# A change to a kernel

A Trainium2 kernel in Tile. Each change is traced through the code before it is run; then its result is given, and at the end why.

## The inputs

From the reference program:

~~~python
D_MODEL = 2048
BATCH = 1
SEQ = 512
DEPTH = 1
N_MIXERS = 4
HEAD_DIM = 64
N_HEADS = D_MODEL // HEAD_DIM
N_KV_HEADS = N_HEADS // 4
GQA_GROUP = N_HEADS // N_KV_HEADS
WINDOW = 128
Q_BLOCK = 128
DIFF_HEADS = D_MODEL // (2 * HEAD_DIM)
DIFF_V_DIM = 2 * HEAD_DIM
HGRN_HEAD_DIM = 128
HGRN_HEADS = D_MODEL // HGRN_HEAD_DIM
HGRN_CHUNK = 64
IDX_HEADS = 16
IDX_DIM = 64
TOPK_MAX = 256
D_FF = 5632
CONV_WIDTH = 3
NUM_BUCKETS = 32
MAX_DISTANCE = 128
RMS_EPS = 1e-6
N_SWA = len(range(0, DEPTH, N_MIXERS))
N_DIFF = len(range(1, DEPTH, N_MIXERS))
N_HGRN = len(range(2, DEPTH, N_MIXERS))
N_DSA = len(range(3, DEPTH, N_MIXERS))
SWA_SPLITS = (N_HEADS * HEAD_DIM, N_KV_HEADS * HEAD_DIM, N_KV_HEADS * HEAD_DIM)
SWA_IN = sum(SWA_SPLITS)
DIFF_SPLITS = (DIFF_HEADS * 2 * HEAD_DIM, DIFF_HEADS * 2 * HEAD_DIM, DIFF_HEADS * DIFF_V_DIM)
DIFF_IN = sum(DIFF_SPLITS)
HGRN_IN = 4 * HGRN_HEADS * HGRN_HEAD_DIM
DSA_IN = sum(DSA_SPLITS)
_drawn_inputs = setup_inputs
def setup_inputs(seed: int = 0) -> dict:
    key = jax.random.key(seed)
    ks = jax.random.split(key, 20)
    f32 = jnp.float32
    def dense(k, shape, fan_in):
        return jax.random.normal(k, shape, f32) * fan_in ** -0.5
    return {
        'x': jax.random.normal(ks[0], (BATCH, SEQ, D_MODEL), f32),
        'rel_bias_table': 0.3 * jax.random.normal(ks[1], (NUM_BUCKETS, N_HEADS), f32),
        'hgrn_lb_logits': 0.5 * jax.random.normal(ks[2], (DEPTH, HGRN_HEADS * HGRN_HEAD_DIM), f32),
        'norm_g': 1.0 + 0.02 * jax.random.normal(ks[3], (DEPTH, 4, D_MODEL), f32),
        'ffn_w_up': dense(ks[4], (DEPTH, D_MODEL, 2 * D_FF), D_MODEL),
        'ffn_conv': dense(ks[5], (DEPTH, CONV_WIDTH, 2 * D_FF), CONV_WIDTH),
        'ffn_w_down': dense(ks[6], (DEPTH, D_FF, D_MODEL), D_FF),
        'swa_w_in': dense(ks[7], (N_SWA, D_MODEL, SWA_IN), D_MODEL),
        'swa_w_out': dense(ks[8], (N_SWA, N_HEADS * HEAD_DIM, D_MODEL), N_HEADS * HEAD_DIM),
        'swa_sinks': 0.5 * jax.random.normal(ks[9], (N_SWA, N_HEADS), f32),
        'diff_w_in': dense(ks[10], (N_DIFF, D_MODEL, DIFF_IN), D_MODEL),
        'diff_w_out': dense(ks[11], (N_DIFF, DIFF_HEADS * DIFF_V_DIM, D_MODEL), DIFF_HEADS * DIFF_V_DIM),
        'diff_lambda': 0.1 * jax.random.normal(ks[12], (N_DIFF, 4, HEAD_DIM), f32),
        'diff_subln_g': 1.0 + 0.02 * jax.random.normal(ks[13], (N_DIFF, DIFF_V_DIM), f32),
        'hgrn_w_in': dense(ks[14], (N_HGRN, D_MODEL, HGRN_IN), D_MODEL),
        'hgrn_w_out': dense(ks[15], (N_HGRN, HGRN_HEADS * HGRN_HEAD_DIM, D_MODEL), HGRN_HEADS * HGRN_HEAD_DIM),
        'hgrn_norm_g': 1.0 + 0.02 * jax.random.normal(ks[16], (N_HGRN, HGRN_HEAD_DIM), f32),
        'dsa_w_in': dense(ks[17], (N_DSA, D_MODEL, DSA_IN), D_MODEL),
        'dsa_w_out': dense(ks[18], (N_DSA, N_HEADS * HEAD_DIM, D_MODEL), N_HEADS * HEAD_DIM),
    }
def setup_inputs(seed=0):
    import zlib
    import numpy as np
    out = dict(_drawn_inputs(seed))
    spreads = {}
    factors = {'swa_sinks': 4.139}
    for name, (base, spread) in spreads.items():
        noise = np.random.default_rng([zlib.crc32(name.encode()), seed]).standard_normal(out[name].shape)
        drawn = base * np.exp(spread * noise) if base else spread * noise
        out[name] = __import__('jax').numpy.asarray(drawn.astype(out[name].dtype))
    for name, factor in factors.items():
        out[name] = (out[name] * factor).astype(out[name].dtype)
    return out
~~~

## The kernel

This version passes the check below.

~~~python
import math
from contextlib import ExitStack
import numpy as np
import concourse.bass as bass
import concourse.tile as tile
from concourse import mybir
from concourse._compat import with_exitstack
from concourse.masks import make_identity
F32 = mybir.dt.float32
F32R = mybir.dt.float32r
AF = mybir.ActivationFunctionType
ALU = mybir.AluOpType
PSUM = bass.MemoryType.PSUM
DRAM = bass.MemoryType.DRAM
P = 128
D = 2048
S = 512
NT = S // P
KT = D // P
DFF = 5632
NF = DFF // P
HD = 64
NH = 32
NKV = 8
WIN = 128
NBUCK = 32
EPS = 1e-6
MASKED = -1.0e30
QH = P // 2
WK = P + QH
BLEN = 2 * P
NP = NF // 2
HALF = S // 2
GB = 4
@with_exitstack
def trunk(ctx, tc, xT, x, grow, table, onehot, masked, sinks, conv,
          wkv, wq, wo, wup, wdn, out):
    nc = tc.nc
    pool = lambda name, bufs, **kw: tc.tile_pool(name=name, bufs=bufs, **kw)
    const = ctx.enter_context(pool("const", 1))
    wraw = ctx.enter_context(pool("wraw", 2))
    wsp = ctx.enter_context(pool("wsp", 5))
    ps = ctx.enter_context(pool("ps", 1, space=PSUM))
    dr = ctx.enter_context(pool("dr", 1, space=DRAM))
    acts = ctx.enter_context(ExitStack())
    act = acts.enter_context(pool("act", 1))
    more = acts.enter_context(ExitStack())
    ring = {"slots": [wsp] * 5 + [more.enter_context(pool("wsp2", 3))] * 3, "next": 0}
    def bank(i):
        return ps.tile([P, 512], F32, name=f"b{i}", bufs=1)
    ah = act.tile([P, NT, KT, P], F32R, name="ah")
    al = act.tile([P, NT, KT, P], F32R, name="al")
    def split(hi, lo, src):
        nc.scalar.activation(hi, src, AF.Copy)
        nc.vector.tensor_tensor(lo, src, hi.bitcast(F32), ALU.subtract)
    def halves():
        p = ring["slots"][ring["next"] % len(ring["slots"])]
        ring["next"] += 1
        return p.tile([P, 1024], F32R, name="wh"), p.tile([P, 1024], F32R, name="wl")
    def ring_of(*slots):
        ring["slots"], ring["next"] = [p for p, n in slots for _ in range(n)], 0
    def weights(dram, u):
        raw = wraw.tile([P, 1024], F32, name="raw")
        nc.sync.dma_start(raw, dram[u])
        hi, lo = halves()
        split(hi, lo, raw)
        return hi, lo
    def mm(o, l, r, start, stop, more=False):
        tc.keep_in_program_order(nc.tensor.matmul(o, l, r, start=start, stop=stop, skip_group_check=more))
    def flip(o, src):
        tc.keep_in_program_order(nc.tensor.transpose(o, src, ident))
    def prod(o, lhs, rhs, start, stop, more=False):
        (lh, ll), (rh, rl) = lhs, rhs
        mm(o, lh, rh, start, False, more)
        mm(o, lh, rl, False, False, more)
        mm(o, ll, rh, False, stop, more)
    def cols(w, k):
        return tuple(t[:, k * P:(k + 1) * P] for t in w)
    def wide(w, k):
        return tuple(t[:, k * 512:(k + 1) * 512] for t in w)
    def moving(kt, t0=0, t1=NT):
        return ah[:, t0:t1, kt, :], al[:, t0:t1, kt, :]
    def station(b, kt):
        return ah[:, b, kt, :], al[:, b, kt, :]
    def project(o, dram, u0):
        o3 = o.rearrange("p (a b) -> p a b", a=NT)
        for u in range(2):
            w = weights(dram, u0 + u)
            for k in range(8):
                kt = u * 8 + k
                prod(o3, cols(w, k), moving(kt), kt == 0, kt == KT - 1)
                yield
    def rstd(r, ss, n, work):
        v = work.tile([P, 4], F32, name="rs")
        nc.vector.tensor_scalar(v[:, 0:1], ss, 1.0 / n, EPS, ALU.mult, ALU.add)
        nc.scalar.activation(v[:, 1:2], v[:, 0:1], AF.Sqrt)
        nc.vector.reciprocal(v[:, 2:3], v[:, 1:2])
        nc.vector.scalar_tensor_tensor(v[:, 3:4], v[:, 2:3], v[:, 0:1], v[:, 2:3], ALU.mult, ALU.mult)
        nc.vector.tensor_scalar(v[:, 3:4], v[:, 3:4], -0.5, 1.5, ALU.mult, ALU.add)
        nc.vector.tensor_tensor(r, v[:, 2:3], v[:, 3:4], ALU.mult)
    ident = const.tile([P, P], F32, name="ident")
    make_identity(nc, ident)
    sink = const.tile([P, NKV, 2], F32, name="sink")
    cw = const.tile([P, 2 * NF, 3], F32, name="cw")
    od = dr.tile([3, 2, P, NT, 512], F32, name="od")
    ed = dr.tile([NH, BLEN], F32, name="ed")
    rd = dr.tile([NT, P], F32, name="rd")
    x2d = dr.tile([NT, P, D], F32, name="x2d")
    hd = dr.tile([2, 2, P, NP, HALF], F32, name="hd")
    td = dr.tile([NP, P, 4, 1024], F32, name="td")
    def in_turn(o, i):
        tc.keep_in_program_order(nc.sync.dma_start(o, i))
    def weight_sums(kp, sums, paced=False):
        t = [sums.tile([P, 1024], F32, name="ts") for _ in range(4)]
        for q in (0, 2, 1, 3):
            (in_turn if paced else nc.gpsimd.dma_start)(t[q], wdn[4 * kp + q])
        yield
        for q, o in ((2, 0), (0, 1), (1, 2), (3, 1)):
            nc.vector.tensor_tensor(t[q], t[q], t[o], ALU.add)
            nc.gpsimd.dma_start(td[kp, :, q, :], t[q])
            yield
    def queue_sums(kp, sums):
        t = [sums.tile([P, 1024], F32, name="ts") for _ in range(4)]
        for q in (2, 0, 1, 3):
            in_turn(t[q], wdn[4 * kp + q])
        def add(q, o):
            nc.gpsimd.dma_start(t[q], o, accum_op=ALU.add)
        def store(q):
            nc.gpsimd.dma_start(td[kp, :, q, :], t[q])
        add(2, wdn[4 * kp])
        add(0, wdn[4 * kp + 1])
        store(2)
        add(1, t[2])
        store(0)
        add(3, t[1])
        store(1)
        store(3)
    def step(g, n=1):
        for _ in range(n):
            next(g, None)
    with ExitStack() as att:
        one = att.enter_context(pool("one", 1))
        rc = one.tile([P, NT], F32, name="rc")
        rb = one.tile([P, S], F32, name="rb")
        vs = one.tile([P, NT, NKV, P], F32R, name="vs")
        kn = one.tile([P, 4, S], F32, name="kn")
        hot = one.tile([P, 2 * BLEN + NH], F32, name="hot")
        oh, mk, tb = hot[:NBUCK, :BLEN], hot[:NH, BLEN:2 * BLEN], hot[:NBUCK, 2 * BLEN:]
        pts = [one.tile([P, 2, 2, 2 * P], F32, name=f"pt{i}") for i in range(2)]
        with ExitStack() as ph:
            pa = ph.enter_context(pool("pa", 3))
            zero = pa.tile([P, S], F32, name="zero", bufs=1)
            nc.vector.memset(zero, 0.0)
            for _ in range(2):
                mm(bank(7), zero[:, :P], zero, True, True)
            nc.scalar.activation(zero[:, 0:1], zero[:, 0:1], AF.Copy)
            first = pa.tile([P, KT + S], F32, name="first", bufs=1)
            gc = first[:, :KT]
            def token_half(b, h, ss):
                r = pa.tile([P, 1024], F32, name="xr")
                nc.sync.dma_start(r, x[b * P:(b + 1) * P, h * 1024:(h + 1) * 1024])
                nc.scalar.activation(r, r, AF.Square, accum_out=ss[:, h:h + 1])
                if h == 1:
                    nc.vector.tensor_tensor(ss[:, 0:1], ss[:, 0:1], ss[:, 1:2], ALU.add)
                    rstd(rc[:, b:b + 1], ss[:, 0:1], D, pa)
            def x_slice(kt, src):
                src = src.rearrange("p (a b) -> p a b", a=NT)
                nc.scalar.activation(ah[:, :, kt, :], src, AF.Copy, scale=gc[:, kt:kt + 1])
                nc.vector.scalar_tensor_tensor(al[:, :, kt, :], src, gc[:, kt:kt + 1],
                                               ah[:, :, kt, :].bitcast(F32), ALU.mult, ALU.subtract)
            pkv = [bank(i) for i in range(8)]
            ss = None
            for kt in range(KT):
                if kt == 0:
                    for h in range(2):
                        r = first[:, KT:] if h == 0 else pa.tile([P, 512], F32, name="xs")
                        c = KT + h * S
                        nc.sync.dma_start(r if h else first, xT[:, c if h else 0:c + S])
                        if h == 0:
                            w = halves()
                            raw = wraw.tile([P, 1024], F32, name="raw")
                            for c in (slice(0, 512), slice(512, 1024)):
                                nc.sync.dma_start(raw[:, c], wkv[0, :, c])
                                split(w[0][:, c], w[1][:, c], raw[:, c])
                        x_slice(h, r)
                elif kt % 2 == 0:
                    r = pa.tile([P, 1024], F32, name="xr")
                    nc.sync.dma_start(r, xT[:, KT + kt * S:KT + (kt + 2) * S])
                    for h in range(2):
                        x_slice(kt + h, r[:, h * 512:(h + 1) * 512])
                if kt:
                    w = weights(wkv, kt)
                if kt == 3:
                    for t, src in ((tb, table), (oh, onehot), (mk, masked)):
                        tc.keep_in_program_order(nc.sync.dma_start(t, src))
                    for e in range(2):
                        nc.sync.dma_start(sink[e * HD:(e + 1) * HD],
                                            sinks[e:e + 1].to_broadcast([HD, 2 * NKV]).rearrange("p (j g) -> p j g", g=2))
                    nc.sync.dma_start(cw, conv)
                if 4 <= kt < 12:
                    if kt % 2 == 0:
                        ss = pa.tile([P, 2], F32, name="ss")
                    token_half((kt - 4) // 2, kt % 2, ss)
                if kt == 12:
                    nc.scalar.dma_start(rd.rearrange("b p -> p b"), rc)
                    nc.scalar.dma_start(rb, rd.rearrange("b p -> (b p)")[None, :].to_broadcast([P, S]))
                for i in range(4):
                    o3 = pkv[i].rearrange("p (a b) -> p a b", a=NT)
                    prod(o3, cols(w, i), moving(kt), kt == 0, kt == KT - 1)
                for b in range(NT):
                    prod(pkv[4 + b], station(b, kt), wide(w, 1), kt == 0, kt == KT - 1)
            for i in range(4):
                nc.vector.tensor_tensor(kn[:, i, :], pkv[i], rb, ALU.mult)
        kvp = att.enter_context(pool("kvp", 2))
        sp = att.enter_context(pool("sp", 3))
        two = att.enter_context(pool("two", 2))
        small = att.enter_context(pool("small", 4))
        for b in range(NT):
            vn = two.tile([P, 512], F32, name="qn")
            nc.vector.tensor_scalar_mul(vn, pkv[4 + b], rc[:, b:b + 1])
            v4 = vn.rearrange("p (j e d) -> p j e d", e=2, d=HD)
            t4 = vs[:, b].rearrange("p (j e) (s d) -> p j e s d", e=2, s=2)
            for e in range(2):
                nc.scalar.activation(t4[:, :, e, e, :], v4[:, :, e, :], AF.Copy)
                nc.vector.tensor_tensor(t4[:, :, e, 1 - e, :], v4[:, :, e, :],
                                        t4[:, :, e, e, :].bitcast(F32), ALU.subtract)
        xk = {}
        bias = {}
        def keys(j):
            i, e = divmod(j, 2)
            a, b = slice(e * HD, (e + 1) * HD), slice((1 - e) * HD, (2 - e) * HD)
            t = kvp.tile([P, 2, S], F32R, name="xk")
            src = kn[a, i, :]
            nc.scalar.activation(t[a, e, :], src, AF.Copy)
            nc.scalar.activation(t[b, 1 - e, :], src, AF.Copy)
            hi = t[a, e, :].bitcast(F32)
            nc.vector.tensor_tensor(t[b, e, :], src, hi, ALU.subtract)
            nc.scalar.activation(t[a, 1 - e, :], t[b, e, :].bitcast(F32), AF.Copy)
            xk[j] = t
            bias[j] = two.tile([P, 2, WK], F32, name="bias")
            for e in range(2):
                nc.scalar.dma_start(bias[j][e * HD:(e + 1) * HD],
                                    bass.AP(tensor=ed.tensor, offset=ed.offset + (4 * j + e) * BLEN,
                                            ap=[[1, HD], [2 * BLEN, 2], [1, WK]]))
        sq = {}
        def proj_q(t):
            pq = bank(t % 2)
            yield from project(pq, wq, 2 * t)
            qn = two.tile([P, S], F32, name="qn")
            nc.vector.scalar_tensor_tensor(qn, pq, HD ** -0.5, rb, ALU.mult, ALU.mult)
            s2 = sp.tile([P, 2 * NT, 2, QH], F32R, name="sq")
            for e in range(2):
                a, b = slice(e * HD, (e + 1) * HD), slice((1 - e) * HD, (2 - e) * HD)
                src = qn[a].rearrange("p (b q) -> p b q", q=QH)
                nc.scalar.activation(s2[a, :, e, :], src, AF.Copy)
                nc.vector.tensor_tensor(s2[b, :, e, :], src, s2[a, :, e, :].bitcast(F32), ALU.subtract)
            sq[t] = s2
        o32 = {}
        nc.gpsimd.memset(pts[0], 0.0)
        nc.gpsimd.memset(pts[1], 0.0)
        class Unit:
            def __init__(self, u):
                self.u = u
                self.j, self.n = divmod(u, NT)
                self.pt = pts[u % 2]
                self.th = {}
            def span(self, s):
                if self.n:
                    return QH * s, WK
                return P, QH * (s + 1)
            def scores(self, s):
                j, n = self.j, self.n
                if s == 0:
                    self.st = small.tile([P, 4, 4], F32, name="st")
                st, pt = self.st, self.pt
                k0, nk = self.span(s)
                pc = bank(2 if self.u == 31 else 2 + (2 * self.u + s + 1) % 3).rearrange("p (g k) -> p g k", g=2)
                for g in range(2):
                    q = sq[2 * j + g][:, 2 * n + s].rearrange("p e q -> p (e q)")
                    for v in range(2):
                        key = xk[j][:, v, (n - 1) * P + k0:(n - 1) * P + k0 + nk]
                        mm(pc[:, g, :nk], q, key, v == 0, v == 1)
                for g in range(2):
                    m = 2 * s + g
                    nc.vector.tensor_tensor_reduce(pt[:, s, g, k0:k0 + nk], pc[:, g, :nk],
                                                   bias[j][:, g, :nk][:, ::-1], 1.0,
                                                   sink[:, j, g:g + 1], ALU.add, ALU.max, st[:, 0, m:m + 1])
                if s == 0:
                    return
                nc.vector.tensor_scalar_mul(st[:, 1, :], st[:, 0, :], -1.0)
                for m in range(4):
                    k0, nk = self.span(m // 2)
                    p = pt[:, m // 2, m % 2, k0:k0 + nk]
                    nc.scalar.activation(p, p, AF.Exp, bias=st[:, 1, m:m + 1], accum_out=st[:, 2, m:m + 1])
                d3 = st[:, 3, :].rearrange("p (s g) -> p s g", s=2)
                nc.vector.tensor_tensor(d3, sink[:, j, None, :].to_broadcast([P, 2, 2]),
                                        st[:, 0, :].rearrange("p (s g) -> p s g", s=2), ALU.subtract)
                nc.scalar.activation(st[:, 3, :], st[:, 3, :], AF.Exp)
                nc.vector.tensor_tensor(st[:, 2, :], st[:, 2, :], st[:, 3, :], ALU.add)
                nc.vector.reciprocal(st[:, 2, :], st[:, 2, :])
                for m in range(4):
                    k0, nk = self.span(m // 2)
                    p = pt[:, m // 2, m % 2, k0:k0 + nk]
                    if m:
                        nc.vector.tensor_scalar_mul(p, p, st[:, 2, m:m + 1])
                    else:
                        nc.scalar.activation(p, p, AF.Copy, scale=st[:, 2, m:m + 1])
            def turn(self, c):
                if c == 0 and self.n == 0:
                    return
                pp = bank(5 + c)
                for m in range(4):
                    flip(pp[:, m * P:(m + 1) * P], self.pt[:, m // 2, m % 2, c * P:(c + 1) * P])
                th = two.tile([P, 512], F32R, name="th")
                tl = two.tile([P, 512], F32R, name="tl")
                split(th, tl, pp)
                self.th[c] = th, tl
            def values(self, c):
                j, n = self.j, self.n
                if c == 0 and n == 0:
                    return
                if c == 0 or n == 0:
                    self.po = bank(7)
                v = vs[:, n - 1 + c, j, :]
                for k in range(2):
                    mm(self.po, v, self.th[c][k], k == 0 and (c == 0 or n == 0), c == 1 and k == 1)
                if c == 0:
                    return
                i, e = divmod(j, 2)
                if e == 0:
                    o32[n] = two.tile([P, 512], F32, name="o32", bufs=4)
                o, po = o32[n], self.po
                a, b = slice(e * HD, (e + 1) * HD), slice((1 - e) * HD, (2 - e) * HD)
                nc.scalar.activation(o[a], po[b], AF.Copy)
                nc.vector.tensor_tensor(o[a], po[a], o[a], ALU.add)
                if e == 0:
                    return
                if i == 3:
                    hi, lo = ah[:, n, 12:16, :], al[:, n, 12:16, :]
                else:
                    hi = two.tile([P, 4, P], F32R, name="oh", bufs=1)
                    lo = two.tile([P, 4, P], F32R, name="ol", bufs=1)
                src = o.rearrange("p (s g q) -> p s g q", s=2, q=QH)
                split(hi.rearrange("p g (s q) -> p s g q", s=2), lo.rearrange("p g (s q) -> p s g q", s=2), src)
                if i < 3:
                    for v, t in enumerate((hi, lo)):
                        nc.sync.dma_start(od[i, v, :, n, :], t.bitcast(F32).rearrange("p g q -> p (g q)"))
        def reload(i):
            for v, t in enumerate((ah, al)):
                nc.sync.dma_start(t[:, :, 4 * i:4 * i + 4, :].bitcast(F32),
                                  od[i, v].rearrange("p n (g q) -> p n g q", g=4))
        d0 = {}
        uo = {}
        def first_out():
            for i in range(3):
                reload(i)
            for toks, bs in (((0, 1), (0, 1)), ((2, 3), (3, 4))):
                for b, k in zip(toks, bs):
                    d0[b] = bank(k)
                for u in range(6):
                    if u not in uo:
                        uo[u] = weights(wo, u)
                    for b in toks:
                        for k in range(2):
                            prod(d0[b], station(b, 2 * u + k), wide(uo[u], k), u + k == 0, False)
                            yield
        def fillers():
            for t in range(2, 16):
                yield from proj_q(t)
            yield from first_out()
        events = {}
        def plan(at, f, *a):
            events.setdefault(at, []).append((f, a))
        for u in range(NKV * NT):
            t = Unit(u)
            at = 32 * t.j + 6 + (8 if t.j < NKV - 1 else 6) * t.n
            if t.n == 0 and u:
                plan(at - 10, keys, t.j)
            plan(at, t.scores, 0)
            plan(at + (3 if u == 31 else 1), t.scores, 1)
            for c in range(2):
                plan(at + 11 + c, t.turn, c)
                plan(at + 18 + c, t.values, c)
        for t in range(2):
            for _ in proj_q(t):
                pass
            if t == 0:
                pe = bank(7)
                mm(pe[:NH, :BLEN], tb, oh, True, True)
                nc.vector.tensor_tensor(mk, pe[:NH, :BLEN], mk, ALU.add)
                nc.scalar.dma_start(ed, mk)
                keys(0)
        at = 0
        for _ in fillers():
            for f, a in events.pop(at, ()):
                f(*a)
            at += 1
        for k in sorted(events):
            for f, a in events[k]:
                f(*a)
    with ExitStack() as op:
        sums = op.enter_context(pool("tso", 4))
        acc = op.enter_context(pool("acc", 1, side="right"))
        y = acc.tile([P, NT, D], F32, name="y")
        gp = op.enter_context(pool("gp", 1))
        xs = op.enter_context(pool("xs", 2))
        small = op.enter_context(pool("small2", 4))
        g1 = gp.tile([P, D], F32, name="g1")
        g2 = gp.tile([P, D], F32, name="g2")
        nc.scalar.dma_start(g1, grow[0:1, :].to_broadcast([P, D]))
        nc.scalar.dma_start(g2, grow[1:2, :].to_broadcast([P, D]))
        ss = gp.tile([P, NT, 4], F32, name="ssm")
        def evac_m(b, d, o):
            c = slice(d * 512, (d + 1) * 512)
            junk = xs.tile([P, 512], F32, name="junk")
            nc.scalar.activation(junk, o, AF.Square, accum_out=ss[:, b, d:d + 1])
            nc.vector.tensor_tensor(y[:, b, c], o, g1[:, c], ALU.mult)
        def finish_tok(b):
            s1 = small.tile([P, 4], F32, name="s1")
            nc.vector.tensor_reduce(s1[:, 0:1], ss[:, b, :], mybir.AxisListType.X, ALU.add)
            rstd(s1[:, 1:2], s1[:, 0:1], D, small)
            xt = xs.tile([P, D], F32, name="xt")
            nc.sync.dma_start(xt, x[b * P:(b + 1) * P, :])
            s2 = small.tile([P, 4], F32, name="s2")
            for h in range(2):
                c = slice(h * 1024, (h + 1) * 1024)
                nc.vector.scalar_tensor_tensor(y[:, b, c], y[:, b, c], s1[:, 1:2], xt[:, c], ALU.mult, ALU.add)
                nc.scalar.activation(xt[:, c], y[:, b, c], AF.Square, accum_out=s2[:, h:h + 1])
            nc.scalar.dma_start(x2d[b], y[:, b, :])
            nc.vector.tensor_tensor(s2[:, 2:3], s2[:, 0:1], s2[:, 1:2], ALU.add)
            rstd(s2[:, 3:4], s2[:, 2:3], D, small)
            for h in range(4):
                c = slice(h * 512, (h + 1) * 512)
                nc.vector.scalar_tensor_tensor(xt[:, c], y[:, b, c], s2[:, 3:4], g2[:, c], ALU.mult, ALU.mult)
            return xt
        xn = {}
        def turn_tok(b, kt, bks):
            if kt % 4 != 2:
                return
            h = kt // 4
            pp = bank(bks[h])
            for k in range(4):
                flip(pp[:, k * P:(k + 1) * P], xn[b][:, (4 * h + k) * P:(4 * h + k + 1) * P])
            d = (slice(None), b, slice(4 * h, 4 * h + 4))
            split(ah[d].rearrange("p a b -> p (a b)"), al[d].rearrange("p a b -> p (a b)"), pp)
        def oproj(d, o):
            for u in range(8):
                w = weights(wo, 8 * d + u)
                for b in range(NT):
                    for k in range(2):
                        kt = 2 * u + k
                        prod(o[b], station(b, kt), wide(w, k), kt == 0, kt == KT - 1)
                if u % 4 == 0:
                    g = weight_sums(2 * d - 2 + u // 4, sums)
                step(g, (1, 0, 2, 3)[u % 4])
            for b in range(NT):
                evac_m(b, d, o[b])
        w = [weights(wo, u) for u in (6, 7)]
        for b in range(NT):
            for k in range(4):
                prod(d0[b], station(b, 12 + k), wide(w[k // 2], k % 2), False, k == 3)
            evac_m(b, 0, d0[b])
        oproj(1, [bank(k) for k in (2, 5, 6, 7)])
        oproj(2, [bank(k) for k in (0, 1, 3, 4)])
        ws = [weights(wo, 24 + u) for u in range(8)]
        for b, bk in enumerate((2, 5, 6, 7)):
            o = bank(bk)
            for kt in range(KT):
                prod(o, station(b, kt), wide(ws[kt // 2], kt % 2), kt == 0, kt == KT - 1)
                if b > 1:
                    turn_tok(b - 2, kt, (0, 1, 3, 4))
                if b < 2:
                    if kt == 0:
                        g = weight_sums(4 + b, sums)
                    if kt in (0, 9, 11, 13, 15):
                        step(g)
            evac_m(b, 3, o)
            xn[b] = finish_tok(b)
        wu = {(h, u): weights(wup, 2 * h + u) for h in range(4) for u in range(2)}
        o = [bank(k) for k in (0, 1, 2, 5)]
        def up_part(t0, turns=()):
            for h in range(4):
                o3 = o[h].rearrange("p (a b) -> p a b", a=NT)[:, t0:t0 + 2, :]
                for kt in range(KT):
                    prod(o3, cols(wu[h, kt // 8], kt % 8), moving(kt, t0, t0 + 2), kt == 0, kt == KT - 1)
                    if h in turns:
                        turn_tok(turns[h], kt, (3, 4, 6, 7))
        up_part(0, {2: 2, 3: 3})
        up_part(2)
    more.close()
    ring_of((wsp, 5))
    batches = [(g, min(g + GB, NP)) for g in range(0, NP, GB)]
    hq = {}
    def fetch(m, par, g0, g1):
        t, k0 = next((t, k) for t, k, k1 in hq[m, par] if k <= g0 < k1)
        in_turn(t[:, g0 - k0:g1 - k0, :], hd[m, par, :, g0:g1, :])
    def part(q, g0, g1):
        t, k0 = next((t, k) for t, k, k1 in hq[q] if k <= g0 < k1)
        return t[:, g0 - k0:g1 - k0, :]
    def act_form(first, second, sign, g0, g1):
        n = g1 - g0
        a = part(first, g0, g1)
        hi, lo = (v[:, :n * HALF].rearrange("p (k t) -> p k t", t=HALF) for v in halves())
        if second is None:
            nc.scalar.activation(hi, a, AF.Copy, scale=-1.0)
            nc.vector.scalar_tensor_tensor(lo, a, -1.0, hi.bitcast(F32), ALU.mult, ALU.subtract)
        else:
            t = fap.tile([P, GB, HALF], F32, name="fa")[:, :n, :]
            nc.vector.tensor_tensor(t, a, part(second, g0, g1), ALU.subtract if sign < 0 else ALU.add)
            split(hi, lo, t)
        return hi, lo
    def weight_form(src, kp):
        raw = raws["pools"][raws["next"] % 4].tile([P, 1024], F32, name="raw")
        raws["next"] += 1
        table, q = src
        in_turn(raw, td[kp, :, q, :] if table else wdn[4 * kp + q])
        hi, lo = halves()
        split(hi, lo, raw)
        return hi, lo
    with ExitStack() as us:
        fp = us.enter_context(pool("fp", 1))
        cp = us.enter_context(pool("cp", 2))
        held = us.enter_context(ExitStack())
        keepers = held.enter_context(pool("tk", 1, side="right"))
        temps = us.enter_context(ExitStack())
        def conv_half(o, f, half):
            c = cp.tile([P, S], F32, name=f"c{half}")
            w = cw[:, half * NF + f, :]
            nc.scalar.activation(c, o, AF.Copy, scale=w[:, 2:3])
            nc.vector.scalar_tensor_tensor(c[:, 1:], o[:, :S - 1], w[:, 1:2], c[:, 1:], ALU.mult, ALU.add)
            nc.vector.scalar_tensor_tensor(c[:, 2:], o[:, :S - 2], w[:, 0:1], c[:, 2:], ALU.mult, ALU.add)
            return c
        def gate(f, o):
            cg = conv_half(o[0], f, 0)
            nc.scalar.activation(cg, cg, AF.Silu)
            cv = conv_half(o[1], f, 1)
            nc.vector.tensor_tensor(cv, cg, cv, ALU.mult)
            kp, par = divmod(f, 2)
            nc.gpsimd.dma_start(hd[:, par, :, kp, :].rearrange("m p t -> p m t"),
                              cv.rearrange("p (m t) -> p m t", m=2))
        def quarter(t, m, u):
            return t[:, 2 * m:2 * m + 2, 8 * u:8 * u + 8, :]
        forms = {}
        for n in (5, 6, 4):
            forms[n] = [fp.tile([P, 2, 8, P], F32R, name=f"f{n}{v}") for v in "hl"]
        forms[2] = [quarter(t, 1, 0) for t in (ah, al)]
        forms[3] = [quarter(t, 0, 1) for t in (ah, al)]
        forms[7] = [quarter(t, 0, 0) for t in (ah, al)]
        forms[1] = [quarter(t, 1, 1) for t in (ah, al)]
        kept = {n: keepers.tile([P, 2, 8, P], F32, name=f"k{n}") for n in (7, 1)}
        pieces = temps.enter_context(pool("xp", 1))
        blocks = temps.enter_context(pool("xb", 2))
        def settle(n, t, k, sign):
            hi, lo = (v[:, :, k, :] for v in forms[n])
            nc.scalar.activation(hi, t, AF.Copy, scale=sign)
            if sign < 0:
                nc.vector.scalar_tensor_tensor(lo, t, sign, hi.bitcast(F32), ALU.mult, ALU.subtract)
            else:
                nc.vector.tensor_tensor(lo, t, hi.bitcast(F32), ALU.subtract)
        def token_sums(c):
            k = slice(4 * c, 4 * c + 4)
            r = []
            for u in range(2):
                t = pieces.tile([P, NT, 4, P], F32, name=f"x{u}")
                d = (slice(None), slice(None), slice(8 * u + 4 * c, 8 * u + 4 * c + 4))
                nc.vector.tensor_tensor(t, ah[d].bitcast(F32), al[d].bitcast(F32), ALU.add)
                r.append(t)
            a11, a12, a21, a22 = r[0][:, 0:2], r[1][:, 0:2], r[0][:, 2:4], r[1][:, 2:4]
            for n, a, b, op, sign in ((5, a12, a21, ALU.add, -1.0), (6, a11, a12, ALU.subtract, 1.0),
                                      (4, a12, a22, ALU.add, -1.0), (7, a11, a21, ALU.add, 0),
                                      (1, a21, a22, ALU.subtract, 0)):
                t = blocks.tile([P, 2, 4, P], F32, name="xf") if sign else kept[n][:, :, k, :]
                nc.vector.tensor_tensor(t, a, b, op)
                if sign:
                    settle(n, t, k, sign)
        def up(f):
            o = [bank(k) for k in (3, 4)]
            for half in range(2):
                for _ in project(o[half], wup, 4 * f + 2 * half):
                    pass
            gate(f, o)
        def block(f, r, c):
            t = bw.tile([P, 1024], F32, name="bw")
            in_turn(t, wup[4 * f + 2 * c + r])
            return t
        def form(t):
            w = halves()
            split(*w, t)
            return w
        def begin(f):
            b11, b21 = block(f, 0, 0), block(f, 1, 0)
            t = wraw.tile([P, 1024], F32, name="raw")
            nc.vector.tensor_tensor(t, b11, b21, ALU.add)
            w2 = form(t)
            b12 = block(f, 0, 1)
            return b11, b21, t, w2, b12, form(b12)
        def up_by_tokens(f):
            o = [bank(k) for k in (2, 5)]
            w = {(h, u): weights(wup, 4 * f + 2 * h + u) for h in range(2) for u in range(2)}
            ready = None
            for m in range(2):
                for h in range(2):
                    if m == 1 and h == 1:
                        ready = begin(f + 1)
                    o3 = o[h].rearrange("p (a b) -> p a b", a=NT)[:, 2 * m:2 * m + 2, :]
                    for kt in range(KT):
                        prod(o3, cols(w[h, kt // 8], kt % 8), moving(kt, 2 * m, 2 * m + 2), kt == 0, kt == KT - 1)
                n = (7, 1)[m]
                for c in range(2):
                    k = slice(4 * c, 4 * c + 4)
                    settle(n, kept[n][:, :, k, :], k, (-1.0, 1.0)[m])
            gate(f, o)
            return ready
        gate(0, o[0:2])
        token_sums(0)
        gate(1, o[2:4])
        token_sums(1)
        up(2)
        temps.close()
        bw = us.enter_context(pool("bw", 6))
        un = us.enter_context(pool("un", 1))
        ready = up_by_tokens(3)
        held.close()
        tsu = ExitStack()
        sums = tsu.enter_context(pool("tsu", 4, side="right"))
        def times(o, n, w, fresh):
            o3 = o[:, :HALF].rearrange("p (a b) -> p a b", a=2)
            a = forms[n]
            for k in range(8):
                prod(o3, cols(w, k), tuple(v[:, :, k, :] for v in a), fresh and k == 0, k == 7, not fresh)
        def shot(o, name):
            t = un.tile([P, HALF], F32, name=name)
            nc.scalar.activation(t, o[:, :HALF], AF.Copy)
            return t
        def up_pair(f, g, ready=None):
            X, Y, Z = (bank(k) for k in ((0, 1, 6), (3, 4, 7))[f % 2])
            ug = un.tile([P, S], F32, name="ug", bufs=2)
            uv = un.tile([P, S], F32, name="uv", bufs=2)
            b11, b21, t, w2, b12, w7 = ready or begin(f)
            times(X, 2, w2, True)
            s1 = shot(X, "s1")
            step(g)
            times(Z, 7, w7, True)
            s7 = shot(Z, "s7")
            nc.vector.tensor_tensor(t, t, b12, ALU.add)
            times(X, 5, form(t), False)
            s2 = shot(X, "s2")
            step(g)
            nc.vector.tensor_tensor(b11, b11, b12, ALU.add)
            times(Z, 6, form(b11), False)
            b22 = block(f, 1, 1)
            nc.vector.tensor_tensor(t, t, b22, ALU.add)
            times(X, 3, form(t), False)
            s3 = shot(X, "s3")
            step(g)
            nc.vector.tensor_tensor(ug[:, :HALF], Z[:, :HALF], s2, ALU.subtract)
            times(Y, 1, form(b21), True)
            nc.vector.tensor_tensor(uv[:, :HALF], s3, s7, ALU.subtract)
            times(X, 4, form(b22), False)
            nc.vector.tensor_tensor(ug[:, HALF:], s1, Y[:, :HALF], ALU.subtract)
            nc.scalar.activation(uv[:, HALF:], X[:, :HALF], AF.Copy, scale=-1.0)
            return ug, uv
        kp = 6
        for f in range(4, NF):
            i = f - 4
            if (i == 1 or i and i % 5 == 0) and kp < NP:
                work = weight_sums(kp, sums, True)
                step(work)
                kp += 1
            adding = i == 2 or i > 5 and i % 5 == 1
            u = up_pair(f, work if adding else iter(()), None if i else ready)
            if f < NF - 1:
                gate(f, u)
            if adding:
                step(work)
                if kp < NP:
                    queue_sums(kp, sums)
                    kp += 1
        assert kp == NP
        tsu.close()
        early = ctx.enter_context(pool("early", 1, side="right"))
        hq[1, 0] = [(early.tile([P, 8, HALF], F32, name="hq10"), 0, 8)]
        wraw2 = ctx.enter_context(pool("wraw2", 2, side="right"))
        for g0, g1 in batches[:2]:
            fetch(1, 0, g0, g1)
        raws = {"pools": (wraw, wraw, wraw2, wraw2), "next": 0}
        ahead = act_form((1, 0), None, -1, *batches[0]), [weight_form((1, 2), kp) for kp in range(2)]
        gate(NF - 1, u)
    acts.close()
    fap = ctx.enter_context(pool("fap", 2, side="right"))
    ring_of((wsp, 5), (ctx.enter_context(pool("wsp3", 3)), 3))
    acc = ctx.enter_context(pool("acc2", 1))
    y = acc.tile([P, NT, D], F32, name="y")
    g3 = acc.tile([P, D], F32, name="g3")
    rest = ctx.enter_context(pool("rest", 1))
    hq[1, 0].append((rest.tile([P, NP - 8, HALF], F32, name="hq10b"), 8, NP))
    for m, par in ((0, 1), (1, 1)):
        hq[m, par] = [(rest.tile([P, NP, HALF], F32, name=f"hq{m}{par}"), 0, NP)]
    small = ctx.enter_context(pool("small3", 4))
    last = ctx.enter_context(ExitStack())
    hq[0, 0] = [(last.enter_context(pool("hq00", 1)).tile([P, NP, HALF], F32, name="hq00"), 0, NP)]
    coming = [(1, 0, *g) for g in batches[2:]] + [(*q, *g) for q in ((0, 0), (0, 1), (1, 1)) for g in batches]
    nc.scalar.dma_start(g3, grow[2:3, :].to_broadcast([P, D]))
    XB, ZB = (3, 4, 6, 7), (0, 1, 2, 5)
    def multiply(o, kp, af, g0, wf, t, e, fresh):
        lhs = tuple(v[:, kp - g0, t * P:(t + 1) * P] for v in af)
        prod(o[2 * t + e], lhs, wide(wf, e), fresh and kp == 0, kp == NP - 1, not fresh)
    def product(o, form, src, fresh, tail=0, ahead=(None, ())):
        kept = []
        for g0, g1 in batches:
            af = act_form(*form, g0, g1) if g0 or not ahead[0] else ahead[0]
            for kp in range(g0, g1):
                wf = ahead[1][kp] if kp < len(ahead[1]) else weight_form(src, kp)
                if 3 <= raws["next"] - 1 <= 6 or coming and kp % 2 == 0 and raws["next"] > 7:
                    fetch(*coming.pop(0))
                if kp >= NP - tail:
                    kept.append((kp, af, g0, wf))
                    continue
                for t in range(2):
                    for e in range(2):
                        multiply(o, kp, af, g0, wf, t, e, fresh)
        return kept
    def quad(m, n):
        return [(o, y[:, 2 * m + o // 2, n * 1024 + (o % 2) * 512:n * 1024 + (o % 2) * 512 + 512]) for o in range(4)]
    def keep(o, m, n):
        for i, t in quad(m, n):
            nc.scalar.activation(t, o[i], AF.Copy)
    def combine(o, m, n, swap):
        for i, t in quad(m, n):
            a, b = (o[i], t) if swap else (t, o[i])
            nc.vector.tensor_tensor(t, a, b, ALU.subtract)
    sums = {}
    def square(b, n, src):
        if b not in sums:
            sums[b] = small.tile([P, 8], F32, name="s1")
        s1 = sums[b]
        junk = ep.tile([P, 512], F32, name="junk", bufs=2)
        nc.scalar.activation(junk, src, AF.Square, accum_out=s1[:, n:n + 1])
        c = slice(n * 512, (n + 1) * 512)
        nc.vector.tensor_tensor(y[:, b, c], src, g3[:, c], ALU.mult)
    def finish(b, cuts):
        s1 = sums[b]
        x2 = ep.tile([P, D], F32, name="x2", bufs=2)
        nc.sync.dma_start(x2, x2d[b])
        nc.vector.tensor_reduce(s1[:, 5:6], s1[:, 0:4], mybir.AxisListType.X, ALU.add)
        rstd(s1[:, 7:8], s1[:, 5:6], D, small)
        for c0, c1 in zip(cuts, cuts[1:]):
            nc.vector.scalar_tensor_tensor(x2[:, c0:c1], y[:, b, c0:c1], s1[:, 7:8], x2[:, c0:c1], ALU.mult, ALU.add)
            nc.sync.dma_start(out[b * P:(b + 1) * P, c0:c1], x2[:, c0:c1])
    x_, z_ = [bank(k) for k in XB], [bank(k) for k in ZB]
    a11, a12, a21, a22 = (0, 0), (0, 1), (1, 0), (1, 1)
    product(x_, (a21, None, -1), (1, 2), True, ahead=ahead)
    product(z_, (a11, a21, 1), (0, 1), True)
    keep(x_, 1, 0)
    product(x_, (a12, a21, 1), (1, 1), False)
    keep(z_, 0, 1)
    product(z_, (a12, a11, -1), (1, 0), False)
    last.close()
    ep = ctx.enter_context(pool("ep", 1))
    keep(x_, 0, 0)
    product(x_, (a12, None, -1), (1, 3), False)
    combine(z_, 0, 0, False)
    z_ = [bank(k) for k in ZB]
    for b in range(2):
        for n in range(2):
            square(b, n, y[:, b, n * 512:(n + 1) * 512])
    product(z_, (a22, a21, -1), (0, 2), True)
    combine(x_, 0, 1, False)
    for b in range(2):
        for n in range(2, 4):
            square(b, n, y[:, b, n * 512:(n + 1) * 512])
        finish(b, (0, 1024, 2048))
    tail = product(x_, (a12, a22, 1), (0, 3), False, tail=5)
    combine(z_, 1, 0, True)
    for b in range(2, 4):
        for n in range(2):
            square(b, n, y[:, b, n * 512:(n + 1) * 512])
    for t in range(2):
        for e in range(2):
            for kp, af, g0, wf in tail:
                multiply(x_, kp, af, g0, wf, t, e, False)
            square(2 + t, 2 + e, x_[2 * t + e])
        finish(2 + t, (0, 1024, 2048) if t == 0 else (0, 512, 1024, 1536, 2048))
def _bucket_constants():
    m = np.arange(BLEN)
    dist = m - (QH - 1)
    n = np.maximum(dist, 0)
    exact = NBUCK // 2
    ratio = np.log(np.maximum(n, 1).astype(np.float32) / exact) / math.log(128 / exact)
    large = np.minimum(exact + (ratio * (NBUCK - exact)).astype(np.int32), NBUCK - 1)
    bucket = np.where(n < exact, n, large)
    live = (dist >= 0) & (dist < WIN)
    onehot = ((bucket[None, :] == np.arange(NBUCK)[:, None]) & live[None, :]).astype(np.float32)
    masked = np.broadcast_to(np.where(live, 0.0, MASKED).astype(np.float32), (NH, BLEN))
    return onehot, np.ascontiguousarray(masked)
def _stationary(w):
    k, n = w.shape
    return np.ascontiguousarray(w.reshape(2, 8, P, n // P, P).transpose(3, 0, 2, 1, 4)).reshape(n // P * 2, P, 1024)
def _moving(w, group):
    k, n = w.shape
    t = w.reshape(k // (group * P), group // 2, 2, P, n // 512, 512).transpose(0, 4, 1, 3, 2, 5)
    return np.ascontiguousarray(t).reshape(-1, P, 1024)
def _layout(x, rel_bias_table, norm_g, ffn_w_up, ffn_conv, ffn_w_down, swa_w_in, swa_w_out, swa_sinks):
    x = x[0]
    win = swa_w_in[0]
    up = ffn_w_up[0].reshape(D, 2, NF, P).transpose(0, 2, 1, 3).reshape(D, 2 * DFF)
    wo = swa_w_out[0].reshape(4, 2, 4, HD, D).transpose(0, 2, 1, 3, 4).reshape(D, D)
    onehot, masked = _bucket_constants()
    return {
        "xT": np.concatenate([norm_g[0, 0].reshape(KT, P).T,
                              x.T.reshape(KT, P, S).transpose(1, 0, 2).reshape(P, KT * S)], axis=1),
        "x": np.ascontiguousarray(x),
        "grow": np.ascontiguousarray(norm_g[0, 1:4]),
        "table": np.ascontiguousarray(rel_bias_table),
        "onehot": onehot,
        "masked": masked,
        "sinks": np.ascontiguousarray(swa_sinks[0].reshape(NH // 2, 2).T),
        "conv": np.ascontiguousarray(ffn_conv[0].reshape(3, 2 * NF, P).transpose(2, 1, 0)),
        "wkv": np.ascontiguousarray(win[:, D:].reshape(KT, P, 1024)),
        "wq": _stationary(win[:, :D]),
        "wo": _moving(wo, KT),
        "wup": _stationary(up),
        "wdn": np.ascontiguousarray(ffn_w_down[0].reshape(NP, 2, P, 2, 1024).transpose(0, 1, 3, 2, 4)).reshape(-1, P, 1024),
    }
def kernel(x, rel_bias_table, hgrn_lb_logits, norm_g, ffn_w_up, ffn_conv, ffn_w_down,
           swa_w_in, swa_w_out, swa_sinks, diff_w_in, diff_w_out, diff_lambda, diff_subln_g,
           hgrn_w_in, hgrn_w_out, hgrn_norm_g, dsa_w_in, dsa_w_out):
    import concourse.bacc as bacc
    from concourse.bass_utils import run_bass_kernel_spmd
    arrays = _layout(*(np.asarray(a) for a in (x, rel_bias_table, norm_g, ffn_w_up, ffn_conv, ffn_w_down,
                                                swa_w_in, swa_w_out, swa_sinks)))
    nc = bacc.Bacc("TRN2", target_bir_lowering=False, num_devices=1, dynamic_dma_scratch_size=1024)
    args = [nc.dram_tensor(f"in_{n}", a.shape, mybir.dt.from_np(a.dtype), kind="ExternalInput").ap()
            for n, a in arrays.items()]
    args.append(nc.dram_tensor("out_0", (S, D), F32, kind="ExternalOutput").ap())
    with tile.TileContext(nc, schedule_with_timeline_sim=True) as tc:
        trunk(tc, *args)
    r = run_bass_kernel_spmd(nc, [{f"in_{n}": a for n, a in arrays.items()}], core_ids=[0])
    return r.results[0]["out_0"].reshape(1, S, D)
~~~

## The check

Each version is built for the chip and then run in the instruction-level simulator with its race detector on. The run must end, and the outputs must be finite and agree with the reference within bounds. A version can fail by a data race, a semaphore race, a deadlock, NaN or inf, wrong values, a read of memory that it has not written, or a refusal by the build. The simulator fills memory that was never written with NaN and refuses most reads of bytes that still belong to an earlier tile. Tile gives a tile its slot at its first write; tiles of one tag take their slots in the order in which the code first writes them, while other ready work may be reordered; a deadlock over slots is found when the kernel is built.

## Change 1, to the kernel above

~~~diff
--- before.py
+++ after.py
@@ -146,7 +146,8 @@
         kn = one.tile([P, 4, S], F32, name="kn")
         hot = one.tile([P, 2 * BLEN + NH], F32, name="hot")
         oh, mk, tb = hot[:NBUCK, :BLEN], hot[:NH, BLEN:2 * BLEN], hot[:NBUCK, 2 * BLEN:]
-        pts = [one.tile([P, 2, 2, 2 * P], F32, name=f"pt{i}") for i in range(2)]
+        pts = [one.tile([P, 2, 3 * P], F32, name=f"pt{i}") for i in range(2)]
+        vz = [one.tile([P, 2, P], F32R, name=f"vz{i}") for i in range(2)]
         with ExitStack() as ph:
             pa = ph.enter_context(pool("pa", 3))
             zero = pa.tile([P, S], F32, name="zero", bufs=1)
@@ -258,21 +259,28 @@
         o32 = {}
         nc.gpsimd.memset(pts[0], 0.0)
         nc.gpsimd.memset(pts[1], 0.0)
+        for t in vz:
+            nc.gpsimd.memset(t.bitcast(F32), 0.0)
         class Unit:
             def __init__(self, u):
                 self.u = u
                 self.j, self.n = divmod(u, NT)
                 self.pt = pts[u % 2]
-                self.th = {}
+                self.tb = {}
+                self.vz = vz[u % 2]
             def span(self, s):
                 if self.n:
                     return QH * s, WK
                 return P, QH * (s + 1)
+            def probs(self, m):
+                s, g = divmod(m, 2)
+                k0, nk = self.span(s)
+                return self.pt[:, g, k0 + P * s:k0 + P * s + nk]
             def scores(self, s):
                 j, n = self.j, self.n
                 if s == 0:
                     self.st = small.tile([P, 4, 4], F32, name="st")
-                st, pt = self.st, self.pt
+                st = self.st
                 k0, nk = self.span(s)
                 pc = bank(2 if self.u == 31 else 2 + (2 * self.u + s + 1) % 3).rearrange("p (g k) -> p g k", g=2)
                 for g in range(2):
@@ -282,15 +290,14 @@
                         mm(pc[:, g, :nk], q, key, v == 0, v == 1)
                 for g in range(2):
                     m = 2 * s + g
-                    nc.vector.tensor_tensor_reduce(pt[:, s, g, k0:k0 + nk], pc[:, g, :nk],
+                    nc.vector.tensor_tensor_reduce(self.probs(m), pc[:, g, :nk],
                                                    bias[j][:, g, :nk][:, ::-1], 1.0,
                                                    sink[:, j, g:g + 1], ALU.add, ALU.max, st[:, 0, m:m + 1])
                 if s == 0:
                     return
                 nc.vector.tensor_scalar_mul(st[:, 1, :], st[:, 0, :], -1.0)
                 for m in range(4):
-                    k0, nk = self.span(m // 2)
-                    p = pt[:, m // 2, m % 2, k0:k0 + nk]
+                    p = self.probs(m)
                     nc.scalar.activation(p, p, AF.Exp, bias=st[:, 1, m:m + 1], accum_out=st[:, 2, m:m + 1])
                 d3 = st[:, 3, :].rearrange("p (s g) -> p s g", s=2)
                 nc.vector.tensor_tensor(d3, sink[:, j, None, :].to_broadcast([P, 2, 2]),
@@ -299,31 +306,39 @@
                 nc.vector.tensor_tensor(st[:, 2, :], st[:, 2, :], st[:, 3, :], ALU.add)
                 nc.vector.reciprocal(st[:, 2, :], st[:, 2, :])
                 for m in range(4):
-                    k0, nk = self.span(m // 2)
-                    p = pt[:, m // 2, m % 2, k0:k0 + nk]
+                    p = self.probs(m)
                     if m:
                         nc.vector.tensor_scalar_mul(p, p, st[:, 2, m:m + 1])
                     else:
                         nc.scalar.activation(p, p, AF.Copy, scale=st[:, 2, m:m + 1])
             def turn(self, c):
-                if c == 0 and self.n == 0:
-                    return
+                blocks = ((0, 1), (2,))[c] if self.n else ((1,), (2,))[c]
+                if c == 0:
+                    low, high = slice(0, QH), slice(QH, P)
+                    for i, (rows, b) in enumerate(((low, self.n), (high, self.n - 1))):
+                        if b >= 0:
+                            nc.gpsimd.tensor_copy(self.vz[rows, i, :], vs[rows, b, self.j, :])
                 pp = bank(5 + c)
-                for m in range(4):
-                    flip(pp[:, m * P:(m + 1) * P], self.pt[:, m // 2, m % 2, c * P:(c + 1) * P])
+                for i, b in enumerate(blocks):
+                    for g in range(2):
+                        flip(pp[:, (2 * i + g) * P:(2 * i + g + 1) * P], self.pt[:, g, b * P:(b + 1) * P])
+                w = 2 * P * len(blocks)
                 th = two.tile([P, 512], F32R, name="th")
                 tl = two.tile([P, 512], F32R, name="tl")
-                split(th, tl, pp)
-                self.th[c] = th, tl
+                split(th[:, :w], tl[:, :w], pp[:, :w])
+                for i, b in enumerate(blocks):
+                    self.tb[b] = [t[:, 2 * P * i:2 * P * (i + 1)] for t in (th, tl)]
             def values(self, c):
                 j, n = self.j, self.n
-                if c == 0 and n == 0:
-                    return
-                if c == 0 or n == 0:
+                if c == 0:
                     self.po = bank(7)
-                v = vs[:, n - 1 + c, j, :]
-                for k in range(2):
-                    mm(self.po, v, self.th[c][k], k == 0 and (c == 0 or n == 0), c == 1 and k == 1)
+                half = self.po[:, 2 * P * c:2 * P * (c + 1)]
+                parts = [(1, self.vz[:, c, :])] if n or c == 0 else []
+                if n or c == 1:
+                    parts.insert(0, (2 * c, vs[:, n - 1 + c, j, :]))
+                for i, (b, v) in enumerate(parts):
+                    for k in range(2):
+                        mm(half, v, self.tb[b][k], i == 0 and k == 0, i == len(parts) - 1 and k == 1)
                 if c == 0:
                     return
                 i, e = divmod(j, 2)
~~~

### Trace

1. Inventory, in diff order.
 - `pts` goes from `[P, 2, 2, 2*P]` to `[P, 2, 3*P]`, and two F32R tiles `vz0`, `vz1` of `[P, 2, P]` join pool `one`.
 - `vz` is memset to 0 on GpSimd through `bitcast(F32)`.
 - `Unit` gains `tb`, `vz` and `probs(m)`. `scores` uses `probs` in its reduce, Exp and scaling.
 - `turn` copies parts of `vs` into `vz`, flips blocks of 128 columns into bank `5 + c`, and splits only the used width.
 - `values` writes bank 7 as two halves of 256 columns.

2. Space in `one`. Old `pts`: 1024 floats, 4096 B, times two is 8192 B. New `pts`: 768 floats, 3072 B, times two is 6144 B. `vz`: 256 floats, 1024 B, times two is 2048 B. The new sum is 8192 B, equal to the old one, so the pool does not grow. The names `vz0` and `vz1` are separate tags, one slot each.

3. Do the packed spans overlap? For n > 0, `span(0)` is (0, 192) and `span(1)` is (64, 192). `probs` adds 128·s, giving columns 0..191 and 192..383, which are disjoint and complete. For n = 0, `span(0)` is (128, 64), columns 128..191; `span(1)` is (128, 128), columns 256..383. The widths match `pc[:, g, :nk]` and the bias slice. The last column is 384, in range.

4. What does each block hold after the flip, for n > 0? Block 0 (columns 0..127) is s=0 over all keys of block n-1. Block 1 has rows 0..63 from s=0, keys 128..191, which is the low half of token block n; its rows 64..127 are s=1, keys 64..127, the high half of token block n-1. Block 2 is s=1 over keys 128..255, all of block n.
 The copies are `(low, self.n)` into `vz[low, 0]` and `(high, self.n - 1)` into `vz[high, 1]`; each other half stays at the memset zero. Values c=0 multiplies block 0 by `vs[n-1]` and block 1 by `vz[:, 0]`. Values c=1 takes block 2 with `vs[n]` and block 1 with `vz[:, 1]`. Each key meets its own value row.

5. n = 0. Turn c=0 takes blocks `(1,)` and c=1 takes `(2,)`. The copy for b = -1 is skipped. Values c=0: `parts = [(1, vz[:, 0])]`, with no insert since n = 0 and c = 0. Values c=1: the first list is empty and `(2, vs[:, 0])` is inserted.
 Columns 192..255 of the probability tile are not written by this unit. Are they NaN? For u=0 the memset on `pts[0]` covers them; for u=4j unit u-2 (n=2) left finite probabilities. They become rows 64..127 of block 1, multiplied by the zero rows of `vz[:, 0]`: finite times zero. No leak.

6. Column order of the output. Flips write `(2*i + g)*P`, so `tb[b]` has g-major 128-column groups, each (e, q). `half` starts at 256·c with c = s. The result is (s, g, e, q), as the unchanged `o.rearrange("p (s g q) -> p s g q", s=2, q=QH)` expects.

7. Bank 7 and written bits. c=0 for n > 0 runs four matmuls: start on the first, stop on the fourth. c=1 then starts in the same bank, over the other columns. The Trainium skill's PSUM page says a starting matmul clears the bits over the whole 2 KiB bank, not the data. The c=0 group is already stopped and gets no further addition, so its sums stay readable. For n = 0 each half is one start and one stop. Could another group land between? Values fall at at+18 and at+19; the next unit's come at at+24 at the earliest, and no other attention work at that point uses bank 7. `self.po` is taken at c=0 for every n, before c=1 uses it.

8. Slots of `th`/`tl`, two each. `tb[1]` lies in the c=0 tile and is now read by `values(1)` too, so that slot is released later. With spacing 8, unit u's `values(1)` and unit u+1's `turn(0)` share at+19, and `plan` appended u's first. With spacing 6 (j = 7), u+1's `turn(0)` falls at at+17, before u's `values(0)`. Does this deadlock?
 TensorE order: flips of u+1 into bank 5, values(0) of u, flips of u+1 into bank 6, values(1) of u. The bank 5 flips need only u's first split; the bank 6 flips only u's second split, whose slot is freed by u-1's `values(1)` at at+13. No TensorE item ahead of u's `values(1)` needs u+1's split, so the slots free and the splits follow. Concrete case: unit 29 turns at 247/248, unit 28 values at 248/249. There is no cycle.

9. Reuse of `vz` and `pts`. `turn(0)` of u+2 comes at at+27, or at+23 with spacing 6, after u's last read at at+19, so Tile sees a plain write-after-read in program order. For `pts`, u+2's `scores(0)` at spacing 6 comes at at+12, the same key as u's `turn(1)`, which was planned first. Ordered.

10. Operands. `nc.gpsimd.tensor_copy` reads `vs` and writes `vz`, both SBUF, F32R to F32R, on partitions 0..63 or 64..127; GpSimd touches no PSUM here. The source was already stored as F32R, so a copy should keep the values. The zero memset is written under F32 while matmul reads F32R; the Trainium skill does not say whether a producer's dtype is checked. Zero is exact in either form, and `reload` also writes `ah` under `bitcast(F32)`, which shows only that DMA is accepted there. A small residue stays open.
 The skill's GPSIMD page warns about consecutive Pool instructions that read partitions written by a different core; the memset and the copies stay on the same partitions, hence the same cores.

11. Names and widths. `tb` as an attribute does not shadow the table slice `tb`; `blocks` and `w` are local in `turn`. `split(th[:, :w], tl[:, :w], pp[:, :w])` reads 512 or 256 columns, exactly those flipped. `tb[0]` exists whenever n > 0 and `tb[1]` always, set in turn c=0; `tb[2]` is set in turn c=1, seven steps ahead of its use.

12. Weighing. No certain fault appears. The riskiest access is the block 1 product, where stale or foreign rows meet `vz`; the line `nc.gpsimd.memset(t.bitcast(F32), 0.0)` together with the row-limited copies closes it. The remaining doubt is a builder rule on F32R producers, and slot timing at j = 7. The forecast is that the version passes.

Verdict before the run: it passes the check (chance of passing: 85 in 100).

### Result

The version passed the check.

## Why change 1 passed

A near version failed with a data race:

~~~text
PsumBankConflict: PSUM bank conflict (core 0): PE WRITE(b7_1214) and the earlier PE WRITE(b7_1214) both use PSUM bank 0, partitions 0-31, and nothing orders them: the earlier instruction is PE instruction #632 and engine PE is only synchronized with PE instructions through #597. PSUM collision: two Tensor Engine matmuls from different row tiles (stationary operands at SBUF partitions 0 and 64, tiling mode 64x128) write the same PSUM bank quadrant (partitions 0-127 and 0-127) without ordering. The PE array runs different row tiles of one tiling mode concurrently; on trn2 this is NRT error 1004 (PSUM_COLLISION) at 4 or more fp32 columns per matmul and silently wrong sums at 1-2 columns.
[cut]
~~~

From that version to this one (the hunks that bear on the fault; 3 others are left out):

~~~diff
--- before.py
+++ after.py
@@ -148,4 +148,5 @@
         oh, mk, tb = hot[:NBUCK, :BLEN], hot[:NH, BLEN:2 * BLEN], hot[:NBUCK, 2 * BLEN:]
         pts = [one.tile([P, 2, 3 * P], F32, name=f"pt{i}") for i in range(2)]
+        vz = [one.tile([P, 2, P], F32R, name=f"vz{i}") for i in range(2)]
         with ExitStack() as ph:
             pa = ph.enter_context(pool("pa", 3))
@@ -259,4 +260,6 @@
         nc.gpsimd.memset(pts[0], 0.0)
         nc.gpsimd.memset(pts[1], 0.0)
+        for t in vz:
+            nc.gpsimd.memset(t.bitcast(F32), 0.0)
         class Unit:
             def __init__(self, u):
@@ -265,12 +268,13 @@
                 self.pt = pts[u % 2]
                 self.tb = {}
+                self.vz = vz[u % 2]
             def span(self, s):
                 if self.n:
                     return QH * s, WK
                 return P, QH * (s + 1)
-            def probs(self, s, g):
+            def probs(self, m):
+                s, g = divmod(m, 2)
                 k0, nk = self.span(s)
-                c = k0 + P * s
-                return self.pt[:, g, c:c + nk]
+                return self.pt[:, g, k0 + P * s:k0 + P * s + nk]
             def scores(self, s):
                 j, n = self.j, self.n
@@ -309,7 +313,10 @@
                         nc.scalar.activation(p, p, AF.Copy, scale=st[:, 2, m:m + 1])
             def turn(self, c):
+                blocks = ((0, 1), (2,))[c] if self.n else ((1,), (2,))[c]
                 if c == 0:
-                    self.tb = {}
-                blocks = ((0, 1), (2,))[c] if self.n else ((1,), (2,))[c]
+                    low, high = slice(0, QH), slice(QH, P)
+                    for i, (rows, b) in enumerate(((low, self.n), (high, self.n - 1))):
+                        if b >= 0:
+                            nc.gpsimd.tensor_copy(self.vz[rows, i, :], vs[rows, b, self.j, :])
                 pp = bank(5 + c)
                 for i, b in enumerate(blocks):
@@ -327,11 +334,10 @@
                     self.po = bank(7)
                 half = self.po[:, 2 * P * c:2 * P * (c + 1)]
-                low, high = slice(0, QH), slice(QH, P)
-                parts = ([(0, n - 1, slice(0, P)), (1, n, low)] if c == 0 else [(1, n - 1, high), (2, n, slice(0, P))])
-                parts = [q for q in parts if q[1] >= 0 and (n or q[0])]
-                for i, (b, vb, rows) in enumerate(parts):
+                parts = [(1, self.vz[:, c, :])] if n or c == 0 else []
+                if n or c == 1:
+                    parts.insert(0, (2 * c, vs[:, n - 1 + c, j, :]))
+                for i, (b, v) in enumerate(parts):
                     for k in range(2):
-                        mm(half, vs[rows, vb, j, :], self.tb[b][k][rows], i == 0 and k == 0,
-                           i == len(parts) - 1 and k == 1)
+                        mm(half, v, self.tb[b][k], i == 0 and k == 0, i == len(parts) - 1 and k == 1)
                 if c == 0:
                     return
~~~

The place most easily broken is block 1, which mixes two half-sets of keys: rows 0..63 belong to token block n, rows 64..127 to n-1. The near version multiplied them as `vs[rows, vb, j, :]` with `rows` equal to `low` or `high`, so stationary operands started at partitions 0 and 64. For n > 0, `values(0)` ended with the `low` product and `values(1)` began with the `high` one, both into `bank(7)`. The message reports that shape: row tiles at 0 and 64, mode 64x128, one bank, unordered. The message names no source line, only b7_1214 and instruction numbers, but every `high` product into bank 7 comes directly after the `low` one of its unit there, so these two calls are the pair.

This version passes `self.vz[:, c, :]` and `vs[:, n - 1 + c, j, :]`, all 128 rows, so no two row tiles exist to run concurrently. `nc.gpsimd.memset(t.bitcast(F32), 0.0)` and the row-limited copies keep the unwanted half zero, so the full-height product gives the same sum. The deciding rule is in the message and in the Trainium skill's PSUM page: different row tiles may not access one bank at the same time, and software must order them.

The trace in hindsight. Steps 4 and 5 decided correctness of the sums: the zero half of `vz` cancels the foreign rows. No step tested row tiles; step 7 treated bank 7 only through written bits, so the hazard that the full-height operand removes was not named.

Step 10 is false: "the memset and the copies stay on the same partitions, hence the same cores." Cores are counted from the operand's start partition. The memset starts at 0, so partitions 64..79 fall to core 4; the `high` copy starts at 64, so they fall to core 0. The simulator's pass does not settle that for a chip; not run there.

Step 3 also miscounts by one: the last column is 383, as its own ranges say, and 384 is only their end. The access is in range all the same.

The pass settles the open F32R producer doubt of step 10 and the slot doubt of step 8 for the check.

To carry over. When a matmul is cut to half its contraction rows, check whether products starting at partitions 0 and 64 reach the same PSUM bank with nothing ordering them; a zero-padded stationary operand over all 128 rows avoids separate row tiles.
